# A change to a kernel

A Trainium2 kernel in raw Bass. Each change is traced through the code before it is run; then its result is given, and at the end why.

## The inputs

From the reference program:

~~~python
D_MODEL = 1024
BATCH = 1
SEQ = 512
DEPTH = 2
MLA_HEADS = 4
QK_NOPE_DIM = 128
QK_ROPE_DIM = 64
QK_HEAD_DIM = QK_NOPE_DIM + QK_ROPE_DIM
V_HEAD_DIM = 128
Q_LORA_RANK = 256
KV_LORA_RANK = 128
ROPE_THETA = 10000.0
SB_HEADS = 4
SB_HEAD_DIM = 128
D_FF = 2816
CONV_WIDTH = 3
BLOCK_Q = 128
SUB = 16
N_SUB = BLOCK_Q // SUB
EPS = 1e-6
N_MOD = 6
MLA_WIDTH = MLA_HEADS * V_HEAD_DIM
SB_WIDTH = SB_HEADS * SB_HEAD_DIM
IN_SPLITS = (Q_LORA_RANK, KV_LORA_RANK, QK_ROPE_DIM, SB_WIDTH, SB_WIDTH, SB_WIDTH, D_MODEL, D_MODEL)
D_IN = sum(IN_SPLITS)
IN_SPLIT_POINTS = [sum(IN_SPLITS[:i + 1]) for i in range(len(IN_SPLITS) - 1)]
CTX_LEN = 256
GRID_W = 64
N_MIXERS = 2
N_HEADS = 16
N_KV_HEADS = 4
HEAD_DIM = D_MODEL // N_HEADS
KV_GROUP = N_HEADS // N_KV_HEADS
ROPE_PAIRS_PER_AXIS = HEAD_DIM // 4
Q_BLOCK = 128
CONV_WIDTH_2 = 31
CONV_PAD = CONV_WIDTH_2 // 2
D_FF_2 = (((8 * D_MODEL + 2) // 3 + 255) // 256) * 256
N_CONV_LAYERS = (DEPTH + N_MIXERS - 1) // N_MIXERS
def setup_inputs(seed=0):
    out = dict(first_inputs(seed))
    for name, value in second_inputs(seed + 1).items():
        if name != "x":
            out[name + "_2"] = value
    return out
def setup_inputs(seed=0):
    import zlib
    import numpy as np
    out = dict(_drawn_inputs(seed))
    spreads = {}
    factors = {'g_norm1': 8.0,
     'b_in': 6.863,
     'g_q_lat': 8.0,
     'g_kv_lat': 8.0,
     'g_q_head': 8.0,
     'g_k_head': 8.0,
     'g_norm2': 6.708,
     'b_conv': 6.88,
     'conv_b_pw1_2': 64.0,
     'conv_b_dw_2': 200.0,
     'conv_ln_g_2': 23.632,
     'conv_ln_b_2': 64.0,
     'conv_b_pw2_2': 64.0,
     'attn_q_g_2': 64.0,
     'attn_k_g_2': 64.0,
     'ctx_2': 4.085,
     'c_ctx_2': 4.177,
     'b_mod_2': 8.0,
     'norm_g_2': 6.834,
     'conv_w_pw1_2': 2.775,
     'conv_w_dw_2': 2.767,
     'attn_wq_2': 2.731,
     'attn_wk_2': 2.722}
    for name, (base, spread) in spreads.items():
        noise = np.random.default_rng([zlib.crc32(name.encode()), seed]).standard_normal(out[name].shape)
        drawn = base * np.exp(spread * noise) if base else spread * noise
        out[name] = __import__('jax').numpy.asarray(drawn.astype(out[name].dtype))
    for name, factor in factors.items():
        out[name] = (out[name] * factor).astype(out[name].dtype)
    return out
~~~

## The kernel

This version passes the check below. Parts that the changes do not touch are left out, as marked.

~~~python
import math
import numpy as np
import concourse.bass as bass
from concourse import mybir
ALU = mybir.AluOpType
ACT = mybir.ActivationFunctionType
AX = mybir.AxisListType
F32 = mybir.dt.float32
F32R = mybir.dt.float32r
I32 = mybir.dt.int32
P = 128
EPS = 1e-6
# ... lines 13 to 15 left out
class Tally:
    def __init__(self, known):
        self.known = known
        self.at = {}
# ... lines 20 to 25 left out
    def mark(self, name, *event, by=1):
        self.raised[name] = self.raised.get(name, 0) + by
        assert (name, event) not in self.at, (name, event)
        self.at[name, event] = self.raised[name]
        return self.sems[name], by
    def ready(self, name, *event):
        if self.known is None:
            return self.sems[name], self.at.get((name, event), 1)
        return self.sems[name], self.known[name, event]
def constants(theta, rope_half, seq, grid_w, pairs):
    i = np.arange(P)
    cols, at = [], {}
    def put(name, a):
        at[name] = (sum(c.shape[1] for c in cols), a.shape[1])
# ... lines 40 to 60 left out
def write(nc, a, out, tally):
    mark, ready = tally.mark, tally.ready
    _, SEQ, D = a["x"].shape
    CTX = a["ctx_2"].shape[1]
    DEPTH = a["w_in"].shape[0]
    KD = D // P
# ... lines 67 to 73 left out
    KVH, HD = 4, 64
    G_HEADS = a["attn_wq_2"].shape[2] // HD
# ... lines 76 to 78 left out
    CUTS = np.cumsum([0, 256, 128, 64, 512, 512, 512, D, D]).tolist()
    C_QL, C_KV, C_KR, C_Q, C_K, C_V, C_GM, C_GS, _ = CUTS
# ... lines 81 to 89 left out
    RAW, WS, TM = 3, 3, 3
# ... lines 91 to 99 left out
    kc_base = nc.sbuf_base
    k_ctx = sb("k_ctx", [KVH, CTX])
    v_ctx = sb("v_ctx", [CTX // P, KVH * HD])
    BOTH = SEQ + CTX
    spare = sb("mod_room", [512])
    sb("mod_room2", [512])
    MOD_COLS = 4 * 512
    mod_w = nc.alloc_sbuf_tensor_at("mod_w", [P, MOD_COLS], F32, offset=int(kc_base))
    mod_row = nc.alloc_sbuf_tensor_at("mod_row", [P, 512], F32, offset=int(kc_base + 4 * MOD_COLS))
    cvec = {1: sb("cvec1", [1, KD]), 2: sb("cvec2", [2, KD])}
    cact = {1: sb("cact1", [KD, 1]), 2: sb("cact2", [KD, 2])}
    MOD = {(b, l): sb(f"mod{b}_{l}", [6 * KD, b]) for b in (1, 2) for l in range(DEPTH)}
    DER = {(b, l): sb(f"der{b}_{l}", [4 * KD, b]) for b in (1, 2) for l in range(DEPTH)}
# ... lines 113 to 148 left out
    def const(name, lo=0, n=None):
        c, w = CST[name]
        return cst[:, c + lo:c + (w if n is None else lo + n)]
    KB = 1024
    small = sb("small", [64])
    tap_cols = sb("tap_cols", [4, QUADS, KD])
    base = nc.sbuf_base
    nc.alloc_sbuf_tensor("arena", [P, 80 * KB // 4], F32)
    def at(name, kb, shape, dt=F32):
        size = int(np.prod(shape)) * 4
        assert kb * KB + size <= 80 * KB, name
        return nc.alloc_sbuf_tensor_at(name, [P, *shape], dt, offset=int(base + kb * KB))
    stage = at("vec_stage", 0, [VT, P])
    xin = {"x": at("x_in", 8, [QT, D]), "c": at("ctx_in", 56, [CTX // P, D])}
# ... lines 163 to 169 stand in the diff
    pos_i = at("pos_i", 24, [SEQ], I32)
    angle, turns = at("angle", 26, [SEQ]), at("turns", 28, [SEQ])
    q_sb, k_sb, v_sb = at("q_sb", 0, [HEADS, SEQ]), at("k_sb", 8, [HEADS, SEQ]), at("v_sb", 16, [QT, HEADS * P])
    ysb_h, ysb_l = at("ysb_h", 0, [HEADS, SEQ], F32R), at("ysb_l", 8, [HEADS, SEQ], F32R)
    qn, kn, v_mla = at("qn", 24, [HEADS, SEQ]), at("kn", 32, [HEADS, SEQ]), at("v_mla", 40, [QT, HEADS * P])
    yml_h, yml_l = at("yml_h", 24, [HEADS, SEQ], F32R), at("yml_l", 32, [HEADS, SEQ], F32R)
    qr, kr, kr0 = at("qr", 48, [2, SEQ]), at("kr", 52, [2, SEQ]), at("kr0", 56, [SEQ])
    ql = at("q_lat", 58, [QL, SEQ])
    ql_h, ql_l = at("ql_h", 62, [QL, SEQ], F32R), at("ql_l", 66, [QL, SEQ], F32R)
    kv = at("kv_lat", 70, [SEQ])
    kv_h, kv_l = at("kv_h", 72, [SEQ], F32R), at("kv_l", 74, [SEQ], F32R)
    vt = [at("vt0", 56, [SEQ]), at("vt1", 78, [SEQ])]
    TRI = sum(SEQ - kb * P for kb in range(QT))
    off = {0: 0, 1: SEQ, 3: SEQ + 384, 2: 2 * SEQ}
# ... lines 184 to 192 left out
    Y = at("Y", 64, [KD, SEQ])
    SPAN = SEQ + PAD + CTX
    C_AT = SEQ + PAD
    PE_FIRST = TAPS - 4 * QUADS
    def pe_from(j):
        return PE_FIRST
    JT = [nc.alloc_sbuf_tensor_at(f"both_tmp{i}", [P, SPAN], F32, offset=int(kc_base + 3136 * i)) for i in range(TM)]
    TMP = {**{("one", i): x for i, x in enumerate(TB)}, **{("both", i): x for i, x in enumerate(JT)}}
    SL = [nc.alloc_sbuf_tensor_at(f"both_gate{i}", [P, BOTH], F32, offset=int(tmp_base + 4 * BOTH * i)) for i in range(2)]
    U = [at(f"U{i}", 3.25 * i, [SPAN + 2 * PAD]) for i in range(2)]
    CV = at("CV", 6.5, [KD, SPAN])
    UQ_W = SPAN + 4 * (QUADS - 1)
    UQ = at("UQ", 31, [4, UQ_W])
    WQ = [at(f"WQ{i}", 44 + 3 * i, [QUADS, 4, 32]) for i in range(2)]
# ... lines 207 to 213 stand in the diff
    v_parts = at("v_parts", 56, [KT, KVH, 3, HD], F32R)
    heads_in = [at(f"heads_in{i}", 74 + 2 * i, [SEQ]) for i in range(3)] + [spare]
    p2 = [nc.alloc_sbuf_tensor_at(f"p2{i}", [P, SEQ + CTX], F32, offset=int(hl_base + 8 * KB + 3 * KB * i)) for i in range(2)]
    p2 += [at(f"p2{i}", 74 + 3 * (i - 2), [SEQ + CTX]) for i in (2, 3)]
    y2_out = nc.alloc_sbuf_tensor_at("y2_out", [P, SEQ], F32, offset=int(tmp_base + 3 * KB))
    p2.append(nc.alloc_sbuf_tensor_at("p24", [P, SEQ + CTX], F32, offset=int(tmp_base)))
    rs2 = [small[:, 32 + i:33 + i] for i in range(5)]
    ri2 = [small[:, 40 + i:41 + i] for i in range(5)]
    pt2_hi = [nc.alloc_sbuf_tensor_at(f"pt2_hi{i}", [P, KT, 2 * P], F32R, offset=int(hl_base - (16 - 6 * i) * KB)) for i in range(2)]
    pt2_lo = [nc.alloc_sbuf_tensor_at(f"pt2_lo{i}", [P, KT, 2 * P], F32R, offset=int(hl_base - (4 - 6 * i) * KB)) for i in range(2)]
    y2_h, y2_l = (q_parts[:, :, :].rearrange("p (j e) n -> p j e n", e=2)[:, :, e, :] for e in range(2))
    Y2 = at("Y2", 32, [KD, SEQ])
    XT = nc.alloc_sbuf_tensor_at("XT", [P, QT, D], F32, offset=int(hl_base - 16 * KB))
    YT = nc.alloc_sbuf_tensor_at("YT", [P, QT, D], F32, offset=int(hl_base))
# ... lines 228 to 251 left out
    def full(job):
        return ready("bank_full%d" % bank_of[job], *job)
    def free(job):
        return tally.sems["bank_free%d" % bank_of[job]], use_of[job]
    def fill(job):
        return mark("bank_full%d" % bank_of[job], *job)
    def empty(job):
        return tally.sems["bank_free%d" % bank_of[job]], 1
    def bank(job, n=SEQ):
        if n > SEQ:
            return banks2(job, n)
        return PS[:, bank_of[job], 0:n]
    def banks2(job, n):
        b = bank_of[job]
        return PS[:, b:b + 2, :].rearrange("p b n -> p (b n)")[:, 0:n]
# ... lines 267 to 274 stand in the diff
        if not isinstance(tag, tuple):
            return "x"
        return tag[1][-1] if tag[0] == "post" else "c" if tag[-1] == "c" else "x"
# ... lines 278 to 284 stand in the diff
        return full(("turned", *job)) if job[0] == "v2" else ready("low_parts", job)
    WARM = 8
    def by_pool(key):
        return key[0] in BLOCK_1_SLABS or key[0:2] == ("dn", 1) or key[0] in ("k2", "v2", "q2")
    def low_ready(key):
        return ready("w_low_pool" if by_pool(key) else "w_low", key)
    block_cm = nc.Block()
    block = block_cm.__enter__()
    NS = {"x": SEQ, "c": CTX}
    SUMMED = ([("n2", l) for l in range(DEPTH)] + [("n1", 1), ("n", 0, "x"), ("post", ("att", "x")), ("post", ("ffn", 1, "x"))]
              + [("post", (*y, x)) for y in (("conv",), ("ffn", 0)) for x in "xc"])
    @block.tensor
    def _(pe):
        def begin(job, ring="work"):
            if ring in ("work", "pair"):
                size = 2 if ring == "pair" else 1
                b = turn_of["work"]
                b += b % size
                b %= 6
                turn_of["work"] = (b + size) % 6
            else:
                b, size = {"stat": 6, "mod": 7}[ring], 1
            begin_at(job, b, size)
        def begin_at(job, b, size):
            bank_of[job] = b
            use_of[job] = uses[b] = uses.get(b, 0) + 1
            for x in range(b, b + size):
                if holder.get(x):
                    pe.wait_ge(*free(holder[x]))
                holder[x] = job
        def slab(key, src, k, w, kind="split"):
            slabs.append((key, src if isinstance(src, list) else [(0, w, src)], k, w, kind))
            split_no[key] = len(split_no)
            pe.wait_ge(*low_ready(key))
# ... lines 319 to 328 left out
        def gemm(job, w, xh, xl, n, cols=slice(0, P), start=True, stop=True, each=None):
# ... lines 330 to 336 left out
        def linear(job, key, src, n):
            begin(job)
            w = slab(key, k_p(src), KD, src.shape[1])
            tally.h_reader[0] = job
            gemm(job, w, Hh, Hl, n).then_inc(*fill(job))
            release[key] = full(job)
            mods()
        def both(job, w, i, cols, x, c, first, last, streams="xc"):
            b, wh, wl = bank_of[job], w[0][:, i, cols], w[1][:, i, cols]
            for o, src, one in ((PS[:, b, :], x, "x"), (PS[:, b + 1, 0:CTX], c, "c")):
                if one in streams:
                    mm = three(o, wh, wl, src[0], src[1], first, last)
            return mm
        def linear_both(job, src, c_tag, kind="split"):
            begin(job, "pair")
            w, hc = slab(job, k_p(src), KD, src.shape[1], kind), h_of(c_tag)
            tally.h_reader[0] = job
            for i in range(KD):
                mm = both(job, w, i, slice(0, P), (Hh[:, i, :], Hl[:, i, :]), (hc[0][:, i, :], hc[1][:, i, :]),
                          i == 0, i == KD - 1)
            mm.then_inc(*fill(job))
            release[job] = full(job)
        def linear_pair_both(tag, *two):
            c_tag = (*tag[:-1], "c")
            hc = h_of(c_tag)
            tally.h_before[tag] = tally.h_before[c_tag] = tally.h_reader[0]
            ws = []
            for job, src, kind in two:
                begin(job, "pair")
                ws.append(slab(job, k_p(src), KD, src.shape[1], kind))
            tally.h_reader[0] = two[1][0]
            for s, t in (("x", tag), ("c", c_tag)):
                for i in range(KD):
                    pe.wait_ge(*ready("h_low", t, i))
                    for (job, _, _), w in zip(two, ws):
# ... lines 372 to 376 left out
        def linear_pair(tag, n, *two):
            tally.h_before[tag] = tally.h_reader[0]
            ws = []
            for job, src, kind in two:
                begin(job)
                ws.append(slab(job, k_p(src), KD, src.shape[1], kind))
            tally.h_reader[0] = two[1][0]
            for i in range(KD):
                pe.wait_ge(*ready("h_low", tag, i))
                for (job, _, _), w in zip(two, ws):
# ... lines 387 to 393 left out
        def stat(job, parts, n, matrix="ones"):
            for ev, lo, hi, first, final in parts:
                if first:
                    begin(job, "stat" if stream(job) == "x" else "mod")
# ... lines 398 to 408 left out
        def summed_stat(tag, c, n):
# ... lines 410 to 414 left out
            if c == KD - 1:
                begin(job, "stat" if stream(job) == "x" else "mod")
# ... lines 417 to 438 left out
        def keep_warm(count=WARM):
# ... lines 440 to 444 left out
            for _ in range(count):
# ... lines 446 to 456 left out
        def mod_rows(block_of, r, w):
            job, b = ("mod", *block_of), block_of[0]
            if r == 0:
                begin(job, "mod")
# ... lines 461 to 464 left out
        def mod_turn(block_of):
            job = ("mod_t", *block_of)
            begin(job)
# ... lines 468 to 471 left out
        def mods():
            pace[0] += 1
            if queue and pace[0] % pace[1] == 0:
# ... lines 475 to 484 left out
                elif what == "turn":
                    mod_turn(block_of)
                    mod_events.append(("column", block_of, len(slabs) + 3))
        def load_x(s):
            n = NS[s]
            for c in range(KD):
                job = ("x_t", s, c)
                begin(job)
# ... lines 493 to 497 left out
        def to_tokens(job, src):
            begin(job)
# ... lines 500 to 502 left out
        def last_turns(j):
# ... lines 504 to 515 left out
            if j == KD - 1:
                begin(job, "stat")
                pe.wait_ge(*ready("sums", (tag, j - 1)))
                pe.wait_ge(*ready("squares", ev))
                for t in range(QT):
                    for part in (SV, SQ[i]):
                        mm = pe.matmul(PS[:, bank_of[job], t:t + 1], part[:, t * P:(t + 1) * P], const("ones", 0, 1),
                                       start=part is SV, stop=part is not SV, skip_group_check=True)
# ... lines 524 to 526 left out
        def ffn_2(l, s):
            n, tag = NS[s], ("f", l, s)
            for half in range(2):
                for f in range(half * FH, (half + 1) * FH):
# ... lines 531 to 533 left out
                    else:
                        for x in "13":
                            linear(("up" + x, l, s, f), ("up" + x, l, s, f), w[x], n)
                down(("dn", 2, l, s), a["ffn_w2_2"][l], half, n, None, last_turns)
        def ffn_both():
            tag, w2 = ("f", 0, "x"), a["ffn_w2_2"][0]
            for lo, hi in F_GROUPS:
                for f in range(lo, hi):
# ... lines 542 to 544 left out
                    else:
                        for x in "13":
                            linear_both(("up" + x, 0, "x", f), w[x], ("f", 0, "c"))
                for j in range(KD):
# ... lines 549 to 552 left out
                    begin(job, "pair")
# ... lines 554 to 564 left out
        def down(name, w_src, half, n, stat_tag, after=None):
            for j in range(KD):
                job = (*name, half, j)
                begin(job)
                for p, (lo, hi) in enumerate(PARTS):
# ... lines 570 to 587 left out
        def conv_both():
            for j in range(KD):
                w = {x: a["conv_w_pw1_2"][0, :, c0 + j * P:c0 + (j + 1) * P] for x, c0 in (("a", 0), ("g", D))}
                if j == 0:
                    linear_pair_both(("n", 0, "x"), *((("pw1" + x, "x", j), w[x], "split") for x in "ag"))
                else:
                    for x in "ag":
                        linear_both(("pw1" + x, "x", j), w[x], ("n", 0, "c"))
                    quad_taps(j - 1)
            for c in range(KD):
                if c == KD - 1:
                    quad_taps(c)
                for s, ring in (("x", "stat"), ("c", "mod")):
                    if c == 0:
                        begin(("mean", s), ring)
# ... lines 603 to 612 left out
            for j in range(1, KD):
                if j > 1:
                    linear_both(("pw2", "x", j), pw2(j), ("ln", "c"))
                norm_stats(("post", ("conv", "x")), j - 1)
            norm_stats(("post", ("conv", "x")), KD - 1)
        def quad_taps(j):
            job = ("taps", j)
            begin(job, "pair")
# ... lines 621 to 623 left out
            for at_s, o in ((slice(0, SEQ), PS[:, b, :]), (slice(C_AT, SPAN), PS[:, b + 1, PAD:PAD + CTX])):
                for q in range(first, QUADS):
                    lag = 4 * (q - first)
                    for g in range(4):
                        mm = pe.matmul(o[32 * g:32 * g + 32, :], WQ[j % 2][:, q, g, :],
                                       UQ[:, g, at_s.start + lag:at_s.stop + lag], start=q == first, stop=q == QUADS - 1,
                                       skip_group_check=True)
            mm.then_inc(*fill(job))
        def pre(tag, n):
            for c in range(KD):
                norm_stat(tag, c, n)
        def attention_inputs():
            tag, c_tag = ("n", 1, "x"), ("n", 1, "c")
            wk = lambda p: a["attn_wk_2"][0, :, p * P:(p + 1) * P]
# ... lines 638 to 650 stand in the diff
                    values_turned(("v2", "c", one[-1]), CTX)
                else:
                    head_stat(one)
                if 0 <= i - CTX_HEADS < KVH // 2:
                    ctx_key_stat(i - CTX_HEADS)
        def head_stat(one):
            name, _, g = one
            job = ("swap2", name, g)
            stat(("ss", *one), [(one, 0, P, True, True)], SEQ, "blocks")
            begin(job)
            pe.wait_ge(*free(one))
# ... lines 662 to 669 stand in the diff
                src = (vt[job[-1] % 2] if job[0] == "v" else head_in(job) if job[1] == "x" else vt_c[job[-1]])
                mm = pe.transpose(bank(("turned", *job))[:, c], src[:, c], const("ident"))
            mm.then_inc(*fill(("turned", *job)))
        def latents(l):
            w_in, tag = a["w_in"][l], ("n1", l)
            linear_pair(tag, SEQ, (("kv", l), w_in[:, C_KV:C_KR], "split"), (("kr", l), w_in[:, C_KR:C_Q], "twice"))
            if l == 0:
                vec_columns(range(1, VT), "vec_in_rest")
            for j in range(QL):
                linear(("ql", l, j), ("ql", l, j), w_in[:, C_QL + j * P:C_QL + (j + 1) * P], SEQ)
            stat(("ss", "kv", l), [(("kv", l), 0, P, True, True)], SEQ)
            stat(("ss", "ql", l), [(("ql", l, j), 0, P, j == 0, j == QL - 1) for j in range(QL)], SEQ)
            for j in range(HEADS):
                linear(("q", l, j), ("q", l, j), w_in[:, C_Q + j * P:C_Q + (j + 1) * P], SEQ)
        def up_latents(l):
# ... lines 685 to 687 left out
            for h in range(HEADS):
                job = ("kn", l, h)
                begin(job)
# ... lines 691 to 693 left out
            for t in range(QT):
                job, tile = ("vm", l, t), slice(t * P, (t + 1) * P)
                begin(job)
# ... lines 697 to 703 left out
            for pair in range(2):
# ... lines 705 to 711 left out
                for h in range(2):
                    job = ("qn", l, 2 * pair + h)
                    begin(job)
                    gemm(job, w, ql_h, ql_l, SEQ, slice(h * P, (h + 1) * P)).then_inc(*fill(job))
                job = ("qr", l, pair)
                begin(job)
                gemm(job, w, ql_h, ql_l, SEQ, slice(2 * P, 3 * P)).then_inc(*fill(job))
                release[key] = full(job)
        def stick_scores(l, h):
            for job, kbs in zip([("z", l, h, i) for i in range(3)], ((0,), (1, 3), (2,))):
                begin(job)
                if h == 0 and job[3] == 0:
                    pe.wait_ge(*free(("k", l, HEADS - 1)))
                for kb in kbs:
                    lo = off[kb] - off[kbs[0]]
                    n = SEQ - kb * P
                    o = bank(job)[:, lo:lo + n]
                    mm = pe.matmul(o, k_sb[:, h, kb * P:(kb + 1) * P], q_sb[:, h, kb * P:], start=True, stop=True,
                                   skip_group_check=True)
                mm.then_inc(*fill(job))
        def keys_and_head_stats(l):
            w_in, tag = a["w_in"][l], ("n1", l)
            for i in range(2 * HEADS):
                if i < HEADS:
                    linear(("k", l, i), ("k", l, i), w_in[:, C_K + i * P:C_K + (i + 1) * P], SEQ)
                else:
                    h = i - HEADS
                    linear(("v", l, h), ("v", l, h), w_in[:, C_V + h * P:C_V + (h + 1) * P], SEQ)
                    if h > 0:
                        values_turned(("v", l, h - 1), SEQ)
# ... lines 742 to 747 left out
            values_turned(("v", l, HEADS - 1), SEQ)
        def swap_halves(l, side, buf):
            for c in range(2):
                job = ("swap", side, l, c)
                begin(job)
                pe.wait_ge(*ready(side + "r_scaled", l, 2 * c + 1))
                pe.matmul(bank(job), const("swap_half"), buf[:, c, :], start=True, stop=True).then_inc(*fill(job))
        def stick_breaking(l):
            def c(h):
                pe.wait_ge(*ready("log_terms", l, h))
                for job, kbs in zip([("c", l, h, i) for i in range(3)], ((0,), (1, 3), (2,))):
                    begin(job)
                    for kb in kbs:
                        lo = off[kb] - off[kbs[0]]
                        for k2 in range(kb, QT):
                            n = SEQ - k2 * P
                            o = bank(job)[:, lo + (k2 - kb) * P:lo + SEQ - kb * P]
                            mm = pe.matmul(o, const("tri" if k2 == kb else "ones"), tl[h % 2][:, off[k2]:off[k2] + n],
                                           start=k2 == kb, stop=k2 == QT - 1, skip_group_check=True)
                    mm.then_inc(*fill(job))
            def y(h):
                job = ("ysb", l, h)
                begin(job)
                pe.wait_ge(*ready("stick_w", l, h))
                if h == 0:
                    pe.wait_ge(*free(("turned", "v", l, HEADS - 1)))
                for kb in range(QT):
                    mm = pe.matmul(bank(job)[:, kb * P:SEQ], v_sb[:, kb, h * P:(h + 1) * P],
                                   tl[h % 2][:, off[kb]:off[kb] + SEQ - kb * P], start=kb == 0, stop=kb == QT - 1,
# ... lines 777 to 790 left out
        def mla(l):
            tiles = [(h, i) for h in range(HEADS) for i in range(QT)]
            def scores(h, i):
                job, n, half = ("s", l, h, i), (i + 1) * P, (h % 2) * ROPE
                begin(job)
# ... lines 796 to 801 left out
            def turn(n, h, i):
                job = ("pt", l, h, i)
                begin(job)
                pe.wait_ge(*ready("p_scaled", l, h, i))
                for kb in range(i + 1):
                    mm = pe.transpose(bank(job)[:, kb * P:(kb + 1) * P], pr[n % 3][:, kb * P:(kb + 1) * P], const("ident"))
                mm.then_inc(*fill(job))
            def pv(n, h, i):
                job = ("ym", l, h)
                if i == 0:
                    begin(job, "stat")
                pe.wait_ge(*free(("pt", l, h, i)))
                for kb in range(i + 1):
                    mm = pe.matmul(bank(job)[:, i * P:(i + 1) * P], v_mla[:, kb, h * P:(h + 1) * P],
                                   pt[n % 2][:, kb * P:(kb + 1) * P], start=kb == 0, stop=kb == i, skip_group_check=True)
# ... lines 817 to 827 left out
        def merge(l):
            w_in, tag = a["w_in"][l], ("n1", l)
            for p in range(KD // 2):
                for j in (2 * p, 2 * p + 1):
                    for g, c0 in (("gm", C_GM), ("gs", C_GS)):
                        linear((g, l, j), (g, l, j), w_in[:, c0 + j * P:c0 + (j + 1) * P], SEQ)
                for b, w_src, yh, yl in (("bm", "w_branch_mla", yml_h, yml_l), ("bs", "w_branch_sb", ysb_h, ysb_l)):
# ... lines 835 to 838 left out
                    for i in range(2):
                        job = (b, l, 2 * p + i)
                        begin(job)
# ... lines 842 to 844 left out
        def ffn_1(l):
            tag = ("n2", l)
            for half in range(2):
                for f in range(half * FH, (half + 1) * FH):
                    w = [a["w_up"][l][:, (s * FC + f) * P:(s * FC + f + 1) * P] for s in range(2)]
                    if f == 0:
                        linear_pair(tag, SEQ, *((("up", l, s, f), w[s], "split") for s in range(2)))
                    else:
                        for s in range(2):
                            linear(("up", l, s, f), ("up", l, s, f), w[s], SEQ)
                down(("dn", 1, l, "x"), a["w_down"][l], half, SEQ,
                     ("n1", l + 1) if l + 1 < DEPTH else ("n", 0, "x"))
                if l == 1 and half == 0:
                    mods_at["load c"] = len(slabs)
                    load_x("c")
        def gqa_attend():
            tiles = [(h, i) for h in range(G_HEADS) for i in range(QT)]
            def scores(n, h, i):
# ... lines 863 to 869 stand in the diff
                for k in (k_hi, k_lo):
                    pe.matmul(PS[:, b, :], q, k[:, g, 0:SEQ], start=k is k_hi, stop=k is k_lo, skip_group_check=True)
                    mm = pe.matmul(PS[:, b + 1, 0:CTX], q, k[:, g, SEQ:], start=k is k_hi, stop=k is k_lo,
                                   skip_group_check=True)
                mm.then_inc(*fill(job))
            def turn(n, h, i):
                job, rest = ("pt2", h, i), ("pt2_ctx", n // 2)
                begin_at(job, 4 + n % 2, 1)
                pe.wait_ge(*ready("p2_scaled", h, i))
                for kb in range(QT):
                    c = slice(kb * P, (kb + 1) * P)
                    mm = pe.transpose(bank(job)[:, c], p2[n % 5][:, c], const("ident"))
                mm.then_inc(*fill(job))
                if n % 2 == 1:
                    begin_at(rest, 6, 1)
                    for m in (n - 1, n):
                        for kb in range(QT, KT):
                            c = (kb - QT) * 2 * P + m % 2 * P
                            mm = pe.transpose(bank(rest)[:, c:c + P], p2[m % 5][:, kb * P:(kb + 1) * P], const("ident"))
                    mm.then_inc(*fill(rest))
            def pv(u):
                h, half = u // 2, u % 2
                job, g = ("y2", h), h * KVH // G_HEADS
                if half == 0:
# ... lines 894 to 899 stand in the diff
                    pe.matmul(o, v, pt2_hi[u % 2][:, kb, :], start=kb == 0, stop=False, skip_group_check=True)
                    mm = pe.matmul(o, v, pt2_lo[u % 2][:, kb, :], start=False, stop=kb == KT - 1, skip_group_check=True)
                mm.then_inc(*(fill(job) if half == 1 else mark("pt2_used", u)))
# ... lines 903 to 908 stand in the diff
                    turn(n - 4, *tiles[n - 4])
            for j in range(KD):
                job = ("wo2", j)
                begin(job)
                w = slab(job, k_p(a["attn_wo_2"][0, :, j * P:(j + 1) * P]), KD, P)
                parts = lambda i: ready("y2_low", i)
                gemm(job, w, y2_h, y2_l, SEQ, each=parts if j == 0 else None).then_inc(*fill(job))
                release[job] = full(job)
                if j > 0:
                    norm_stat(("post", ("att", "x")), j - 1, SEQ)
            norm_stat(("post", ("att", "x")), KD - 1, SEQ)
        def vec_columns(tiles, event):
            pe.wait_ge(*ready(event))
            for v0 in range(tiles[0], tiles[-1] + 1, 4):
                job = ("vec", v0)
                begin(job)
# ... lines 925 to 943 left out
        for l in range(DEPTH):
# ... lines 945 to 952 left out
            for j in range(KD):
                job = ("wo", l, j)
                begin(job)
# ... lines 956 to 968 left out
        pre(("n", 0, "c"), CTX)
# ... lines 970 to 979 left out
    def first_slab(tag):
        return {"n1": ("kv", tag[1]), "n2": ("up", tag[1], 0, 0), "f": ("up1", *tag[1:], 0), "ln": ("pw2", tag[1], 0),
                "n": (("pw1a", "k2")[tag[1]] if tag[0] == "n" else "", tag[-1], 0)}[tag[0]]
# ... lines 983 to 986 left out
    def halves(slab, src, dst):
        _, _, k, w, kind = slab
# ... lines 989 to 993 left out
    def _(dve):
# ... lines 995 to 997 left out
        number = {s[0]: i for i, s in enumerate(slabs)}
        chain_n = [0]
        last = {"mod_t": None}
        sr, newton = {"x": None, "c": None}, {"x": None, "c": None}
        tmp_free, tmp_n = {}, {"one": 0, "both": 0}
        def after(inst, name, *event):
            inst.then_inc(*mark(name, *event))
            return tally.sems[name], tally.at[name, event]
# ... lines 1006 to 1008 left out
        def ahead(key):
            for k, i in slabs_ahead(key, done):
# ... lines 1011 to 1014 left out
                _, low = halves(slab_of[k], raw[number[k] % RAW], Wl[i])
                dve.wait_ge(*ready("w_high", k))
                dve.tensor_tensor(low, src, high.bitcast(F32), ALU.subtract).then_inc(*mark("w_low", k))
        def mod_work(slab_n):
            while mod_events and mod_events[0][2] <= slab_n:
                what, block_of, _ = mod_events.pop(0)
# ... lines 1021 to 1024 left out
        def mod_row_out(block_of):
            job = ("mod", *block_of)
            dve.wait_ge(*full(job))
            if last["mod_t"]:
                dve.wait_ge(*full(last["mod_t"]))
            last["mod_t"] = ("mod_t", *block_of)
# ... lines 1031 to 1041 left out
        def tmp(event, ring="one"):
            i = ring, tmp_n[ring] % TM
            tmp_n[ring] += 1
            tally.tmp_slot[event] = i
# ... lines 1046 to 1118 left out
        def low_of(o, hi, i, n, name, *event):
            tmp_free[i] = after(dve.tensor_tensor(o, TMP[i][:, 0:n], hi.bitcast(F32), ALU.subtract), name, *event)
# ... lines 1121 to 1142 left out
        def conv_both():
# ... lines 1144 to 1148 left out
            def gate(j):
# ... lines 1150 to 1157 left out
                dve.scalar_tensor_tensor(u[:, C_AT + PAD:C_AT + PAD + CTX], bank(a_, BOTH)[:, SEQ:], b, SL[j % 2][:, SEQ:],
# ... lines 1159 to 1289 left out
        def copy_tokens(job, n):
            dst = v_sb if job[0] == "v" else v_ctx
            job, c = ("turned", *job), job[-1]
# ... lines 1293 to 1304 left out
        def attention_inputs():
# ... lines 1306 to 1308 left out
            jobs = attention_jobs
            for i in range(len(jobs) + 2):
                if i < len(jobs):
                    ahead(jobs[i])
                if 1 <= i <= len(jobs):
                    if jobs[i - 1][0] == "v2":
                        values_low(jobs[i - 1], SEQ)
                        copy_tokens(("v2", "c", jobs[i - 1][-1]), CTX)
                    else:
                        name, _, g = jobs[i - 1]
                        x = head_in(jobs[i - 1])[:, :]
                        rope(("swap2", name, g), x, SEQ)
                        rstd(("ss", *jobs[i - 1]), SEQ, HD)
                        sr["x"] = after(dve.tensor_tensor(x, x, SR[:, :], ALU.mult), "head_scaled", *jobs[i - 1])
                if 0 <= i - CTX_HEADS < KVH // 2:
                    head_norm(("k2", "c", i - CTX_HEADS), CTX)
                if i >= 2 and jobs[i - 2][0] != "v2":
                    low_parts(jobs[i - 2])
        def values_low(job, n):
# ... lines 1328 to 1330 left out
            dve.tensor_tensor(one[:, :, :, 1, :], bank(("turned", *job), n).rearrange("p (t g d) -> p t g d", t=QT, g=2),
                              one[:, :, :, 0, :].bitcast(F32), ALU.subtract)
            i = dve.tensor_copy(one[:, :, :, 2, :], one[:, :, :, 0, :].bitcast(F32))
            i.then_inc(*empty(("turned", *job)))
        def low_parts(job):
            name, _, g = job
            src = head_in(job)
            dve.wait_ge(*ready("high_parts", job))
            if name == "k2":
# ... lines 1340 to 1392 left out
        def stick_logits(l, h):
# ... lines 1394 to 1396 left out
            for i, (lo, n) in ((1, (off[1], 512)), (2, (off[2], 256))):
# ... lines 1398 to 1400 left out
                for kb in ((1, 3) if i == 1 else (2,)):
                    d = slice(off[kb] - lo, off[kb] - lo + P)
# ... lines 1403 to 1423 left out
        for l in range(DEPTH):
# ... lines 1425 to 1469 left out
            def weights_of(h):
                for i, (lo, n) in enumerate(((0, 512), (off[1], 512), (off[2], 256))):
# ... lines 1472 to 1605 left out
        for n in range(len(tiles) + 10):
            if n < len(tiles):
# ... lines 1608 to 1611 left out
                dve.tensor_reduce(nm[n % 3], banks2(job, SEQ + CTX), AX.X, ALU.min).then_inc(*mark("neg_max2", *tiles[n]))
# ... lines 1613 to 1645 left out
    def _(act):
        keys = [s[0] for s in slabs]
        slab_of = {s[0]: s for s in slabs}
        number = {s[0]: i for i, s in enumerate(slabs)}
# ... lines 1650 to 1670 left out
        def evict(job, o, n, func=ACT.Copy, bias=None, scale=1.0):
# ... lines 1672 to 1674 left out
            kw = {} if bias is None else {"bias": bias}
            act.activation(o, bank(job, n), func, scale=scale, **kw).then_inc(*empty(job))
        def square(event, src, n, rows=slice(0, P), bias=0.0):
            if event[1] == KD - 2 and ("ss", event[0]) in sums_over:
                ln_and_exp()
            if event[0] in SUMMED and event[1] == 0:
                job = ("ss", event[0])
                if sums_over[job][1]:
                    act.wait_ge(*sums_over[job][1])
                act.activation(STATS[stream(job)][0][:, 0:n], src, ACT.Square, bias=bias).then_inc(*mark("squares", event))
                return
            i = sq_n[0]
            assert tally.squares[i] == event, (tally.squares[i], event)
            if i >= 2:
                act.wait_ge(*tally.square_free[tally.squares[i - 2]]())
            act.activation(SQ[i % 2][rows, 0:n], src, ACT.Square, bias=bias).then_inc(*mark("squares", event))
# ... lines 1691 to 1702 left out
        def tb(event):
            return TMP[tally.tmp_slot.get(event, ("one", 0))]
# ... lines 1705 to 1719 left out
        def norms_to_h(kind, l, ctx_ready):
            x, c = (kind, l, "x"), (kind, l, "c")
            what = 3 if kind == "f" else 0
            norm_to_h(x, SEQ, lambda j: col(2, l, "x", what, j), lambda: squares_of_x(c, CTX, ctx_ready))
            norm_to_h(c, CTX, lambda j: col(2, l, "c", what, j))
# ... lines 1725 to 1760 left out
        def squares_of_y(tag, j):
            square((("post", (*tag, "x")), j), YB[:, j, 0:SEQ], SEQ)
            square((("post", (*tag, "c")), j), YB[:, j, SEQ:], CTX)
        def ffn_both():
            norms_to_h("f", 0, lambda c: ready("x_new", ("conv", "c"), c))
            for lo, hi in F_GROUPS:
# ... lines 1767 to 1777 left out
                for j in range(KD):
# ... lines 1779 to 1783 left out
                    elif hi == FC:
# ... lines 1785 to 1788 left out
        def high_of(o, event, n, name, *e):
            act.activation(o, tb(event)[:, 0:n], ACT.Copy).then_inc(*mark(name, *e))
# ... lines 1791 to 1825 left out
        def attention_inputs():
            norms_to_h("n", 1, lambda c: ready("x_new", ("ffn", 0, "c"), c))
            jobs = attention_jobs
            for i in range(len(jobs) + 2):
                g = i - CTX_HEADS
                if 0 <= g < KVH // 2:
                    square(("k2", "c", g), k_ctx[:, g, :], CTX)
                if i < len(jobs):
                    name, _, c = job = jobs[i]
                    ahead(job)
                    o = head_in(job)[:, :]
                    if i >= len(heads_in):
                        act.wait_ge(*head_in_free(jobs[i - len(heads_in)]))
                    if name != "q2":
                        act.wait_ge(*full(job))
                        act.activation(k_ctx[:, c, :] if name == "k2" else vt_c[c][:, :], bank(job, BOTH)[:, SEQ:], ACT.Copy)
                    if name == "v2":
                        evict(job, o, SEQ)
                    else:
                        act.wait_ge(*full(job))
                        square(job, bank(job), SEQ)
                        if name == "q2":
                            act.wait_ge(*ready("query_gain"))
                        evict(job, o, SEQ, ACT.Identity, None, vec("q_g" if name == "q2" else "k_g"))
                if 1 <= i <= len(jobs):
                    if jobs[i - 1][0] != "v2":
                        root(("ss", *jobs[i - 1]), SEQ)
                    else:
                        c = jobs[i - 1][-1]
                        turned = ("turned", *jobs[i - 1])
                        act.wait_ge(*full(turned))
                        act.activation(v_parts[:, 0:QT, 2 * c:2 * c + 2, 0, :],
                                       bank(turned).rearrange("p (t g d) -> p t g d", t=QT, g=2), ACT.Copy)\
                           .then_inc(*mark("v_high", c))
                if 0 <= g < KVH // 2:
                    root(("ss", "k2", "c", g), CTX)
                if i >= 2 and jobs[i - 2][0] != "v2":
                    high_parts(jobs[i - 2])
        def high_parts(job):
            name, _, g = job
            src = head_in(job)
            act.wait_ge(*ready("head_scaled", *job))
            if name == "k2":
# ... lines 1869 to 1875 left out
        for i, (o, src) in enumerate(pieces[0]):
# ... lines 1877 to 1889 left out
        for l in range(DEPTH):
# ... lines 1891 to 1942 left out
            for i in range(2 * HEADS):
# ... lines 1944 to 1952 left out
                else:
# ... lines 1954 to 1956 left out
                    if h >= 2:
                        act.wait_ge(*full(("turned", "v", l, h - 2)))
# ... lines 1959 to 1998 left out
            for p in range(KD // 2):
                for j in (2 * p, 2 * p + 1):
                    for g, (name, c0) in enumerate((("gm", C_GM), ("gs", C_GS))):
# ... lines 2002 to 2004 left out
                        evict((name, l, j), sgm[2 * (j % 2) + g][:, :], SEQ, ACT.Sigmoid, b_in(c0 + j * P))
# ... lines 2006 to 2048 left out
        for n in range(len(tiles) + 9):
            if n < len(tiles):
# ... lines 2051 to 2055 left out
                act.activation(p2[n % 5][:, :], banks2(job, SEQ + CTX), ACT.Exp, bias=nm[n % 3], scale=-1.0,
# ... lines 2057 to 2089 left out
    def _(pool):
        for i, (o, src) in enumerate(pieces[1]):
            pool.dma_start(o, src).then_inc(*mark("vec_in_rest", *([i] if i + 1 < len(pieces[1]) else []), by=16))
        def weight_low(d):
            one = slabs[d]
            src, high = halves(one, raw[d % RAW], Wh[d % WS])
            _, low = halves(one, raw[d % RAW], Wl[d % WS])
            pool.wait_ge(*ready("w_high", one[0]))
            pool.tensor_tensor(low, src, high.bitcast(F32), ALU.subtract).then_inc(*mark("w_low_pool", one[0]))
        number = {one[0]: d for d, one in enumerate(slabs)}
        for d, one in enumerate(slabs):
# ... lines 2101 to 2118 left out
        def own(inst, *event):
            inst.then_inc(*mark("ctx_parts", *event))
            return ready("ctx_parts", *event)
        def ctx_keys(e):
            at_e = slice(e * HD, (e + 1) * HD)
            src = k_ctx[at_e, 0:KVH // 2, :]
            for d in range(2):
                pool.wait_ge(*own(pool.tensor_copy(k_hi[d * HD:(d + 1) * HD, e::2, SEQ:], src), "k", e, d))
            for d in range(2):
                low = pool.tensor_tensor(k_lo[d * HD:(d + 1) * HD, e::2, SEQ:], src, k_hi[at_e, e::2, SEQ:].bitcast(F32),
                                         ALU.subtract)
                pool.wait_ge(*own(low, "k_low", e, d))
        def ctx_values(c, *event):
            v = v_ctx[:, :, c * P:(c + 1) * P].rearrange("p t (g d) -> p t g d", g=2)
            one = v_parts[:, QT:, 2 * c:2 * c + 2, :, :]
            for b in (0, 2):
                pool.wait_ge(*own(pool.tensor_copy(one[:, :, :, b, :], v), "v", c, b))
            low = pool.tensor_tensor(one[:, :, :, 1, :], v, one[:, :, :, 0, :].bitcast(F32), ALU.subtract)
# ... lines 2137 to 2154 stand in the diff
            pool.tensor_scalar(p2[n % 5][:, :], p2[n % 5][:, :], ri2[n % 5], None, ALU.mult)\
                .then_inc(*mark("p2_scaled", h, i))
    @block.sync
    def _(sp):
        def load_x(s):
            for t in range(NS[s] // P):
                last = t == NS[s] // P - 1
                sp.dma_start(xin[s][:, t, :], (a["x"] if s == "x" else a["ctx_2"])[0, t * P:(t + 1) * P, :])\
                  .then_inc(*mark("x_in", s, *([] if last else [t]), by=16))
        cv_in = lambda o, v: (o, v.rearrange("(p t) -> p t", t=KD))
        sp.dma_start(cst[:, :], cst_dram[:, :]).then_inc(*mark("const_in", by=16))
        loads = [cv_in(cvec[2][:, 0, :], a["c_2"][0]), cv_in(cvec[2][:, 1, :], a["c_ctx_2"]),
                 cv_in(cvec[1][:, 0, :], a["c"][0])]
        for i, (o, src) in enumerate(loads):
            sp.dma_start(o, src).then_inc(*mark("c_in", *([] if i == 2 else [i]), by=16))
        sp.dma_start(pos_i[:, :], a["positions"][0:1, :].broadcast_to([P, SEQ])).then_inc(*mark("pos_in", by=16))
        load_x("x")
        def load_slab(n, src, k, w, key):
            o = raw[n % RAW][:, 0:k * w].rearrange("p (k c) -> p k c", k=k)
            for lo, hi, piece in src:
                last = [] if hi == w else [lo]
                sp.dma_start(o[:, :, lo:hi], piece).then_inc(*mark("raw_in%d" % (n % RAW), key, *last, by=16))
        for r in range(KD):
            if r == KD - 1:
                for n, (key, src, k, w, _) in enumerate(slabs[0:2]):
# ... lines 2180 to 2192 left out
        number = {s[0]: i for i, s in enumerate(slabs)}
        before = None
        for n, (key, src, k, w, kind) in enumerate(slabs):
            while mod_units and n >= (before[2] + 5 if before else 4):
                block_of, r, _ = unit = mod_units.pop(0)
# ... lines 2198 to 2200 left out
                b, l, c0 = block_of[0], block_of[1], block_of[2] * MOD_COLS
                w_mod = (a["w_ada"] if b == 1 else a["w_mod_2"])[l, :, c0:c0 + MOD_COLS]
# ... lines 2203 to 2214 left out
            if n >= RAW:
                sp.wait_ge(*low_ready(slabs[n - RAW][0]))
# ... lines 2217 to 2229 left out
merged_low head_scaled high_parts low_parts ctx_parts v_high pt2_high neg_max2 p2_scaled sum_inverse pt2_used query_gain y2_high y2_other y2_low y_gained out_rows stored dve_chain act_chain""".split()
NAMES = ("x c positions w_ada b_ada g_norm1 w_in b_in g_q_lat w_uq g_kv_lat w_ukv g_q_head g_k_head w_branch_mla "
         "w_branch_sb w_out g_norm2 w_up w_conv b_conv w_down c_2 ctx_2 c_ctx_2 w_mod_2 b_mod_2 norm_g_2 "
         "conv_w_pw1_2 conv_b_pw1_2 conv_w_dw_2 conv_b_dw_2 conv_ln_g_2 conv_ln_b_2 conv_w_pw2_2 conv_b_pw2_2 "
         "attn_wq_2 attn_wk_2 attn_wv_2 attn_wo_2 attn_q_g_2 attn_k_g_2 ffn_w1_2 ffn_w3_2 ffn_w2_2").split()
def kernel(**inputs):
# ... lines 2236 to 2239 left out
    for _ in range(2):
# ... lines 2241 to 2249 left out
~~~

## The check

Each version is built for the chip and then run in the instruction-level simulator with its race detector on. The run must end, and the outputs must be finite and agree with the reference within bounds. A version can fail by a data race, a semaphore race, a deadlock, NaN or inf, wrong values, a read of memory that it has not written, or a refusal by the build. The simulator fills memory that was never written with NaN and refuses most reads of bytes that still belong to an earlier tile.

## Change 1, to the kernel above

~~~diff
--- before.py
+++ after.py
@@ -163,7 +163,7 @@
     XC = at("XC", 72, [KD, CTX])
     XS = {"x": X, "c": XC}
     STATS = {"x": (SV, SY, ST, SR), "c": tuple(at(f"ctx_stat{i}", 52 + i, [CTX]) for i in range(4))}
-    HC = {c0: [at(f"hc_{x}{c0}", kb, [KD, CTX], F32R) for x, kb in (("h", c0), ("l", c0 + 8))] for c0 in (0, 56)}
+    HC = [at(f"hc_{x}", kb, [KD, CTX], F32R) for x, kb in (("h", 56), ("l", 64))]
     FIRST = MOD_COLS
     w0 = ([nc.alloc_sbuf_tensor_at(f"w0_{i}", [P, FIRST], F32, offset=int(hl_base + (i - 2) * 8 * KB)) for i in range(4)]
           + [at(f"w0_{i}", 32 + 8 * (i - 4), [FIRST]) for i in range(4, 8)])
@@ -207,7 +207,7 @@
     F_GROUPS = [(max(0, hi - 4), hi) for hi in range(FC - 4 * (FC // 4), FC + 1, 4) if hi > 0]
     gb_h, gb_l = at("gb_h", 0, [4, BOTH], F32R), at("gb_l", 12, [4, BOTH], F32R)
     YB = at("YB", 24, [KD, BOTH])
-    vt_c = [at(f"vt_c{i}", 16 + i, [CTX]) for i in range(2)]
+    vt_c = [nc.alloc_sbuf_tensor_at(f"vt_c{i}", [P, CTX], F32, offset=int(kc_base + 4 * MOD_COLS + i * KB)) for i in range(2)]
     KT = (SEQ + CTX) // P
     q_parts = at("q_parts", 0, [2 * KD, SEQ], F32R)
     k_hi, k_lo = at("k_hi", 32, [KVH, SEQ + CTX], F32R), at("k_lo", 44, [KVH, SEQ + CTX], F32R)
@@ -267,8 +267,8 @@
     MOD_BLOCKS = 6 * D // MOD_COLS
     mod_units, mod_events, mods_at = [], [], {}
     sums_over = {}
-    attention_jobs = ([("k2", "x", p) for p in range(KVH // 2)] + [("v2", "x", i) for i in range(2)]
-                      + [("q2", "x", j) for j in range(KD)])
+    attention_jobs = ([("k2", "x", p) for p in range(KVH // 2)] + [("q2", "x", j) for j in range(KD)]
+                      + [("v2", "x", i) for i in range(2)])
     CTX_HEADS = KVH // 2 + 2
     def stream(job):
         tag = job[1]
@@ -278,7 +278,7 @@
     def h_of(tag):
         if tag[-1] != "c":
             return Hh, Hl
-        return HC[0 if tag[0:2] == ("n", 1) else 56]
+        return HC
     def head_in(job):
         return heads_in[attention_jobs.index(job) % len(heads_in)]
     def head_in_free(job):
@@ -638,13 +638,12 @@
             linear_pair_both(tag, *((("k2", "x", p), wk(p), "split") for p in range(2)))
             jobs = attention_jobs
             head_stat(jobs[0])
-            for i in range(2, len(jobs) + 1):
-                if i < len(jobs):
-                    name, _, g = job = jobs[i]
-                    if name == "v2":
-                        linear_both(job, a["attn_wv_2"][0, :, g * P:(g + 1) * P], c_tag)
-                    else:
-                        linear(job, job, a["attn_wq_2"][0, :, g * P:(g + 1) * P], SEQ)
+            for i in range(2, len(jobs)):
+                name, _, g = job = jobs[i]
+                if name == "v2":
+                    linear_both(job, a["attn_wv_2"][0, :, g * P:(g + 1) * P], c_tag)
+                else:
+                    linear(job, job, a["attn_wq_2"][0, :, g * P:(g + 1) * P], SEQ)
                 one = jobs[i - 1]
                 if one[0] == "v2":
                     values_turned(one, SEQ)
@@ -662,8 +661,11 @@
             pe.matmul(bank(job), const("swap_pair"), head_in(one)[:, :], start=True, stop=True).then_inc(*fill(job))
         def ctx_key_stat(g):
             stat(("ss", "k2", "c", g), [(("k2", "c", g), 0, P, True, True)], CTX, "blocks")
-        def values_turned(job, n):
-            begin(("turned", *job))
+        def values_turned(job, n, b=None):
+            if b is None:
+                begin(("turned", *job))
+            else:
+                begin_at(("turned", *job), b, 1)
             pe.wait_ge(*free(("v2", "x", job[-1]) if job[0] == "v2" else job))
             for t in range(n // P):
                 c = slice(t * P, (t + 1) * P)
@@ -863,7 +865,7 @@
                 job, g = ("s2", h, i), h * KVH // G_HEADS
                 begin_at(job, 2 * (n % 2), 2)
                 if (h, i) == (0, 0):
-                    pe.wait_ge(*ready("ctx_parts"))
+                    pe.wait_ge(*ready("ctx_parts", "k_low", 1, 1))
                 if h % 2 == 0 and i == 0:
                     pe.wait_ge(*ready("low_parts", ("q2", "x", h // 2)))
                 q, b = q_parts[:, h, i * P:(i + 1) * P], bank_of[job]
@@ -894,6 +896,8 @@
                     begin(job, "mod")
                 pe.wait_ge(*free(("pt2", h, 2 * half + 1)))
                 pe.wait_ge(*free(("pt2_ctx", u)))
+                if u == 0:
+                    pe.wait_ge(*ready("ctx_parts"))
                 o = bank(job)[:, half * 2 * P:(half + 1) * 2 * P]
                 for kb in range(KT):
                     v = v_parts[:, kb, g, h % 2:h % 2 + 2, :].rearrange("p b d -> p (b d)")
@@ -903,6 +907,10 @@
             for n in range(len(tiles) + 7):
                 if n < len(tiles):
                     scores(n, *tiles[n])
+                if n == 1:
+                    last = attention_jobs[-1]
+                    values_turned(last, SEQ, 4)
+                    values_turned(("v2", "c", last[-1]), CTX, 5)
                 if n >= 8 and n % 2 == 0:
                     pv((n - 8) // 2)
                 if 0 <= n - 4 < len(tiles):
@@ -2137,18 +2145,16 @@
             pool.wait_ge(*own(low, *event))
         for i, job in enumerate(attention_jobs):
             weight_low(number[job])
-            j = i - CTX_HEADS - KVH // 2
-            pool.wait_ge(*low_ready(job))
-            if j == 0:
+            e = i - CTX_HEADS - KVH // 2
+            if 0 <= e < 2:
+                pool.wait_ge(*low_ready(job))
                 pool.wait_ge(*ready("x_new", ("ffn", 0, "x"), KD - 1))
                 pool.wait_ge(*ready("head_scaled", "k2", "c", KVH // 2 - 1))
-            if 0 <= j < 2:
-                ctx_keys(j)
-            elif j == 2:
-                pool.wait_ge(*free(("turned", "v2", "c", 1)))
-                ctx_values(0, "v_low", 0)
-            elif j == 3:
-                ctx_values(1)
+                ctx_keys(e)
+        pool.wait_ge(*low_ready(job))
+        for c, event in enumerate((("v_low", 0), ())):
+            pool.wait_ge(*free(("turned", "v2", "c", c)))
+            ctx_values(c, *event)
         for n in range(G_HEADS * QT):
             h, i = divmod(n, QT)
             pool.wait_ge(*ready("sum_inverse", n))
~~~

### Trace

1. The hunks in order.
   - `HC` becomes one pair of tiles at 56 and 64 KB; the pair at 0 and 8 KB is gone.
   - `vt_c` moves from 16 and 17 KB of the arena to `kc_base + 4 * MOD_COLS`, 1 KB each.
   - `attention_jobs` becomes k2 ×2, q2 ×8, v2 ×2.
   - `h_of` returns `HC`.
   - The PE loop stops at `len(jobs)`, so the last v2 is not turned there.
   - `values_turned` takes an optional bank.
   - The first `scores` waits for `ctx_parts` at `"k_low", 1, 1`.
   - `pv(0)` waits for the final `ctx_parts`.
   - At n == 1 the last v2 is turned into bank 4, and its context half into bank 5.
   - Pool writes context values after its job loop and drops most `low_ready` waits.

2. Arena sizes.
   - `HC` is 8·256·4 = 8 KB per tile, so it covers 56–64 and 64–72.
   - `v_parts` is 6·4·3·64·4 = 18 KB, covering 56–74.
   - `q_parts` covers 0–32, `k_hi` 32–44, `k_lo` 44–56. `heads_in` 0–2 cover 74–80.
   - `HC` therefore now lies under `v_parts` and no longer under `q_parts`.

3. Can `v_parts` be written while a v2 matmul still reads `HC`?
   - Jobs 10 and 11 are v2 0 and v2 1. At PE i=11, `linear_both` of v2 1 is issued first, then `values_turned` of v2 0.
   - The first writer of `v_parts` is ACT at i=11, after `act.wait_ge(*full(turned))` for v2 0.
   - The Trainium skill's TensorE page says matmuls start and complete in program order. That fill therefore follows every read of `HC`.
   - Pool's `ctx_values(0)` waits `free(("turned", "v2", "c", 0))`, later still. DVE's `values_low` reads the same turned bank. The overlap is closed.

4. Can `HC` at 56 be rewritten for ("n",1,"c") while the FFN still reads it?
   - `linear_pair_both` records `tally.h_before[c_tag] = tally.h_reader[0]`, and `linear_both` sets `h_reader` to the last up job of `ffn_both`.
   - The waiting line in `norm_to_h` is left out. The tags n/0, ln and f/0 share these bytes under the same record.
   - `gb_h`, `gb_l` (0–24) and `YB` (24–48) do not reach 56. `ctx_stat` ends at 56.

5. `vt_c` bytes.
   - From `kc_base`: `k_ctx` 0–4096, `v_ctx` 4096–6144, `spare` 6144–8192, `mod_room2` 8192–10240. `vt_c` takes 8192–10240, exactly `mod_room2`.
   - Aliases are `mod_row` (8192–10240) and `JT[2]` (6272–9404). `mod_w` covers `k_ctx`, which is written at jobs 0 and 1, and `JT[2]` covers most of `spare`, written at job 3. The `vt_c` writes come at jobs 10 and 11 on the same ACT queue, after `full` of those jobs.
   - The last modulation unit is not in view. The number of `linear` calls is unchanged.

6. Does the square ring keep its order (`assert tally.squares[i] == event`)?
   - PE stats: k0; i=2 k1; i=3 q0; i=4 q1, c0; i=5 q2, c1; i=6 q3.
   - ACT squares: k0, k1, q0, q1; i=4 c0, q2; i=5 c1, q3. The sequence is identical.
   - Waits two back: c0 needs stat q0 (PE i=3), q2 needs q1 (i=4), c1 needs c0 (i=4), q3 needs q2 (i=5). Each is issued before PE needs that ACT step.
   - Bank 6 frees go q1, c0, q2, c1. ACT roots and DVE run in that order too: `rstd` of jobs[i-1], then `head_norm`.

7. `heads_in` slots.
   - Job 10 uses slot 2 (78–80) and waits `low_parts` of job 6; job 11 uses `spare` and waits on job 7. No v2 precedes a reuse.
   - `p2[3]` (77–80) is written at n=3, after `full` of that score. PE read slot 2 at i=11.
   - `spare` and `vt_c[1]`, read at n=1, underlie no `p2` or `pt2` in the printed offsets relative to `kc_base`.

8. Can the late turn deadlock?
   - DVE at i=12 stops in `values_low` for v2 1; ACT at i=12 stops on `full(turned)`. Both need PE to pass `scores(0)` and `scores(1)`.
   - Those need `low_parts` of q2 0 (DVE i=4), pool's `k_low 1 1` and free banks 0–3.
   - Work-ring banks with start s at i=9. Even s: q7 at s, swap s+1, v2 0 at s+2 and s+3, swap s+4, v2 1 at s and s+1, turned s+2 and s+3. Odd s: v2 1 at s+1 and s+2, turned s+3 and s+4.
   - All are freed by ACT or DVE no later than i=11: evictions, `rope`, `values_low` and `copy_tokens` of v2 0. `low_parts` of q7 is also at DVE i=11. None waits for i=12.
   - Banks 4 and 5 then hold the two turned jobs. `turn(0)` at n=4 begins bank 4 and waits for DVE's free, which needs only the n=1 transposes. No cycle appears.

9. Pool.
   - `ctx_keys` run at i=6 and 7, the same index as before, after `head_scaled` of k2 c 1 (DVE i=5). That needs PE i=5 and weights 0–5, already subtracted.
   - The dropped `low_ready` waits were on Pool's own increments. PE and SP still wait on them, and each `Wl` write waits `w_high` of its slab.
   - `ctx_keys` raises `ctx_parts` 4 times per e, so `k_low 1 1` is 8. Values add 3 each: 11, then 14. `own` waits after each, so 8 means all key parts landed.
   - `ctx_values(1)` waits `free` of the bank 5 job, raised by DVE i=12, and PE's p2 turns come later. No cycle.

10. Does `pv(0)` see all of `v_parts`?
   - Context parts are closed by `pe.wait_ge(*ready("ctx_parts"))` at u == 0, value 14.
   - Token parts: the increment sits on DVE's last `tensor_copy` (`empty`). PE waits for it when `turn(0)` begins bank 4, at n=4, before `pv(0)` at n=8. That the low part follows ACT's `v_high` wait is in left-out lines.

11. `q_parts` is now written from ACT i=4, two iterations earlier.
   - Under it lie `gb_h` and `gb_l`, read by PE before the k2 matmuls. `YB` 24–32 lies under heads of q2 6 and 7.
   - `k_hi` over `YB` 32–44 is written at i=2, once norm n/1 has consumed the new x. The new writes are later than that.

12. Weighing. No fault follows from the printed lines. The riskiest new access is `v_parts` over `HC`, closed by turning v2 0 after v2 1's matmuls on PE. The late turn is closed by banks 0–3 being free by i=11. Remaining doubt lies in left-out waits of `norm_to_h` and the modulation schedule. The forecast is a pass.

Verdict before the run: it passes the check (chance of passing: 82 in 100).

### Result

The version passed the check. It also gave the right result on a Trainium2 chip.

## Why change 1 passed

A near version read memory that it had not written, or went out of bounds:

~~~text
RuntimeError: Attempt to read data for sbuf tensor hc_h0_61 (id: 60) accessed memory that's potentially conflicting with
  - q_parts_137 (line 160, 
~~~

From that version to this one:

~~~diff
--- before.py
+++ after.py
@@ -164,5 +164,5 @@
     XS = {"x": X, "c": XC}
     STATS = {"x": (SV, SY, ST, SR), "c": tuple(at(f"ctx_stat{i}", 52 + i, [CTX]) for i in range(4))}
-    HC = {c0: [at(f"hc_{x}{c0}", kb, [KD, CTX], F32R) for x, kb in (("h", c0), ("l", c0 + 8))] for c0 in (0, 56)}
+    HC = [at(f"hc_{x}", kb, [KD, CTX], F32R) for x, kb in (("h", 56), ("l", 64))]
     FIRST = MOD_COLS
     w0 = ([nc.alloc_sbuf_tensor_at(f"w0_{i}", [P, FIRST], F32, offset=int(hl_base + (i - 2) * 8 * KB)) for i in range(4)]
@@ -279,5 +279,5 @@
         if tag[-1] != "c":
             return Hh, Hl
-        return HC[0 if tag[0:2] == ("n", 1) else 56]
+        return HC
     def head_in(job):
         return heads_in[attention_jobs.index(job) % len(heads_in)]
~~~

The easiest place to break was the context operand `HC`. The v2 jobs now come last in `attention_jobs`, and `linear_both(job, a["attn_wv_2"]..., c_tag)` reads `HC` after the q2 jobs. In the near version `HC[0]` sits at 0 and 8 KB, inside `q_parts` (0 to 32 KB). The q2 heads are written into `q_parts` while v2 has still to read there; the message names exactly that pair, `hc_h0_61` and `q_parts_137`.

Here `HC` is one pair at 56 and 64 KB, covering 56 to 72, clear of `q_parts`, `k_hi` and `k_lo`. The new neighbour is `v_parts`, 56 to 74 KB. Its first writer is ACT, after `act.wait_ge(*full(turned))` for the first v2 job. On PE that turn is issued after `linear_both` of the second v2 job, and the Trainium skill's TensorE page says matmuls start and complete in program order, so every read of `HC` is done first. DVE's `values_low` reads the same turned bank, and Pool waits for `free(("turned", "v2", "c", c))`.

The last turn, at n == 1, touches `v_parts` only after that. `pv` is held by `ready("ctx_parts")` and by the reuse of bank 4.

The trace in hindsight. The forecast was right. Steps 2 and 3 decided it: `HC` leaves `q_parts`, and the turn of the first v2 job follows the last read of `HC`. Step 6's list holds on a recount: k0, k1, q0, q1, c0, q2, c1, q3. So do step 9's counts: 4 per `ctx_keys` call gives 8, then 11 and 14. The pass settles for the simulator, and the stated chip run for the values, the doubts that rested on left-out lines: the wait in `norm_to_h` before `HC` is rewritten, the modulation schedule against `vt_c`, and the order of `v_high` before the low part. The trace did not say that leaving `HC` at 0 would have failed.

To carry over. When jobs are reordered, list every buffer that a moved job still reads and check that no job now ahead of it writes bytes aliased with that buffer; then check the first writer of whatever the buffer is moved over.
